# A change to a kernel

A Trainium2 kernel in Tile. Each change is traced through the code before it is run; then its result is given, and at the end why.

## The inputs

From the reference program:

~~~python
D_MODEL = 1024
BATCH = 1
SEQ = 512
DEPTH = 2
N_BRANCHES = 4
BRANCH_WIDTH = 256
HEAD_DIM = 64
N_HEADS = BRANCH_WIDTH // HEAD_DIM
N_IDX_HEADS = 4
IDX_DIM = 32
TOPK_MAX = 256
CONV_WIDTH = 3
CHUNK = 128
N_GROUPS = 4
GROUP_DIM = BRANCH_WIDTH // N_GROUPS
Q_BLOCK = 128
PLE_DIM = 256
ROPE_THETA = 10000.0
EPS = 1e-6
IDX_W_SCALE = (N_IDX_HEADS * IDX_DIM) ** -0.5
IN_SPLITS = (
    BRANCH_WIDTH, BRANCH_WIDTH, BRANCH_WIDTH,
    N_IDX_HEADS * IDX_DIM, IDX_DIM, N_IDX_HEADS,
    BRANCH_WIDTH, BRANCH_WIDTH, BRANCH_WIDTH,
    BRANCH_WIDTH, BRANCH_WIDTH, BRANCH_WIDTH,
    BRANCH_WIDTH, BRANCH_WIDTH,
    N_BRANCHES * BRANCH_WIDTH,
    N_BRANCHES * D_MODEL,
)
IN_COLS = sum(IN_SPLITS)
kernel_name = "hybrid_dsa_conv_stickbreak_gmlp_block"
_first_inputs = setup_inputs
_narrow_inputs = setup_inputs
~~~

The reference program's inputs, by name, type and shape:

~~~text
x: float32 [1, 512, 1024]
p: float32 [2, 1, 512, 256]
positions: int32 [1, 512]
g_pre: float32 [2, 1024]
w_in: float32 [2, 1024, 8100]
conv_w: float32 [2, 3, 256]
conv_b: float32 [2, 256]
ln_g: float32 [2, 256]
ln_b: float32 [2, 256]
w_spatial: float32 [2, 4, 128, 128]
b_spatial: float32 [2, 4, 128]
b_merge: float32 [2, 4096]
w_branch: float32 [2, 4, 256, 1024]
w_out: float32 [2, 1024, 1024]
g_post: float32 [2, 1024]
w_ple: float32 [2, 256, 1024]
w_ple_gate: float32 [2, 1024, 1024]
~~~

## The kernel

This version passes the check below. Parts that the changes do not touch are left out, as marked.

~~~python
import math
from collections import deque
from contextlib import ExitStack
import numpy as np
import concourse.bass as bass
import concourse.tile as tile
from concourse import mybir
from concourse._compat import with_exitstack
from concourse.masks import make_identity
F32 = mybir.dt.float32
F32R = mybir.dt.float32r
I32 = mybir.dt.int32
AF = mybir.ActivationFunctionType
ALU = mybir.AluOpType
L = 2
S = 512
D = 1024
P = 128
NT = S // P
KT = D // P
W = 256
PLE = 256
# ... lines 23 to 26 left out
QK_SCALE = 64 ** -0.5
MASKED = -3.0e38
TAKEN = -3.4028234663852886e38
BETWEEN = -3.2e38
FAR = -1.0e30
OFF = {}
_o = 0
for _n, _w in (("aq", 256), ("ak", 256), ("av", 256), ("iq", 128), ("ik", 32), ("iw", 4),
               ("bb", 256), ("bc", 256), ("bx", 256), ("cq", 256), ("ck", 256), ("cv", 256),
               ("du", 256), ("dv", 256), ("gate", 1024), ("merge", 4096)):
    OFF[_n] = (_o, _w)
    _o += _w
def _span(name, i=0, n=None):
    o, w = OFF[name]
    n = w if n is None else n
    return list(range(o + i, o + i + n))
# ... lines 43 to 132 stand in the diff
        return (pool or psa).tile([P, 512], F32, tag="ps", name=name)
    offs, o = [], 0
    for l in range(L):
        for kind, n, arg in PLAN:
            offs.append((o, n))
            o += P * n
    total = len(offs)
    raws, halves = {}, {}
    state = {"load": 0, "split": 0, "use": 0}
    def load_to(i):
# ... lines 143 to 149 stand in the diff
    def load(dst, src):
        with tc.issue_after(state["last"]):
            nc.sync.dma_start(dst, src)
        return dst
    def split_to(i):
        while state["split"] < min(i, total):
# ... lines 156 to 163 stand in the diff
            halves[k] = (h, lo)
            state["split"] += 1
    def chunk():
        k = state["use"]
        split_to(k + 1 + AHEAD)
        load_to(k + 1 + AHEAD + RAWB)
        state["use"] += 1
        return halves.pop(k)
    def mm3(ps, a, b, start, stop, **kw):
        (ah, al), (bh, bl) = a, b
        nc.tensor.matmul(ps, ah, bh, start=start, stop=False, **kw)
        nc.tensor.matmul(ps, ah, bl, start=False, stop=False, **kw)
        nc.tensor.matmul(ps, al, bh, start=False, stop=stop, **kw)
    def split(h, lo, src, scale=None):
        if scale is None:
            A.copy(h, src)
            V.tensor_tensor(lo, src, h.bitcast(F32), op=ALU.subtract)
# ... lines 181 to 186 stand in the diff
            q = bg[key]
            while c > 0 and q:
                try:
                    next(q[0])
                    c -= 1
                except StopIteration:
                    q.popleft()
    def drain(key):
        tick(**{key: 1 << 30})
# ... lines 196 to 198 left out
        for hf in range(2):
# ... lines 200 to 202 left out
    ident = consts.tile([P, P], F32, name="ident")
# ... lines 204 to 209 left out
    nc.gpsimd.dma_start(freq, bass.AP(tensor=inv_freq.tensor, offset=inv_freq.offset, ap=[[0, P], [1, 48]]))
    cos64 = consts.tile([P, NT, 2, 32], F32, name="cos64")
    sin64 = consts.tile([P, NT, 2, 32], F32, name="sin64")
    cos32 = consts.tile([P, NT, 2, 16], F32, name="cos32")
    sin32 = consts.tile([P, NT, 2, 16], F32, name="sin32")
    tri = consts.tile([P, P], F32R, name="tri")
    ones = consts.tile([P, P], F32R, name="ones")
# ... lines 217 to 223 stand in the diff
        V.tensor_copy(tri, up)
        V.memset(bias0, 0.0)
        G.affine_select(out=bias0, in_=bias0, pattern=[[-1, P]], compare_op=ALU.is_ge, fill=FAR, base=0, channel_multiplier=1)
        posf = sm("posf", NT)
        V.tensor_copy(posf, posi)
        ang = T("ang", (P, NT, 48))
# ... lines 230 to 234 left out
        V.tensor_scalar(turn, turn, big, None, op0=ALU.add)
        V.tensor_scalar(turn, turn, big, None, op0=ALU.subtract)
        c1 = 6.28125
        c2 = float(np.float32(math.floor((2 * math.pi - c1) * 2 ** 21) / 2 ** 21))
        c3 = float(np.float32(2 * math.pi - c1 - c2))
        for c in (c1, c2, c3):
            V.scalar_tensor_tensor(ang, turn, -c, ang, op0=ALU.mult, op1=ALU.add)
# ... lines 242 to 260 stand in the diff
            V.tensor_tensor(v, parts[0], parts[1], op=ALU.add)
            V.tensor_scalar(v, v, 1.0 / n, EPS, op0=ALU.mult, op1=ALU.add)
        else:
            V.tensor_scalar(v, parts[0], 1.0 / n, EPS, op0=ALU.mult, op1=ALU.add)
        G.tensor_tensor(v, v, neg_half, op=ALU.pow)
        return v
# ... lines 267 to 274 stand in the diff
    def norm_in(l, t, xs, gpre):
        ss = sm("ss", 2)
        for hf in range(2):
            j = T("junk")
            A.activation(j, xs[t, hf], AF.Square, accum_out=ss[:, hf:hf + 1])
        r = rstd_of([ss[:, 0:1], ss[:, 1:2]], D, "rs")
        for hf in range(2):
            h = T("h")
            V.scalar_tensor_tensor(h, xs[t, hf], r, gpre[:, hf * 512:(hf + 1) * 512], op0=ALU.mult, op1=ALU.mult)
            ps = bank("htr")
            for b in range(4):
                nc.tensor.transpose(ps[:, b * P:(b + 1) * P], h[:, b * P:(b + 1) * P], ident)
            sl = slice(t * P, (t + 1) * P)
# ... lines 288 to 322 stand in the diff
        norm_in(0, t, xin, gpre)
        if t == 0:
# ... lines 325 to 346 stand in the diff
            d3 = dst.rearrange("p (h f) -> p h f", h=heads)
            s3 = src.rearrange("p (h f) -> p h f", h=heads)
            c3 = cs[:, t].rearrange("p a f -> p (a f)")[:, None, :].to_broadcast([P, heads, 2 * half])
            V.tensor_tensor(d3, s3, c3, op=ALU.mult)
            tmp = T(name)[:, :n].rearrange("p (h f) -> p h f", h=heads)
# ... lines 352 to 355 left out
        def use_t1(t, ps):
            r = T("qkr")
            rope(r, ps, cos64, sin64, 8, t, "ropet")
            tp = bank("qktr")
            for b in range(4):
                nc.tensor.transpose(tp[:, b * P:(b + 1) * P], r[:, b * P:(b + 1) * P], ident)
            pv = tp.rearrange("p (b s) -> p b s", b=4)
# ... lines 363 to 365 left out
            sl = slice(t * P, (t + 1) * P)
            split(kT[0][:, :, sl], kT[1][:, :, sl], pv[:, 2:4])
        def use_t2(t, ps):
# ... lines 369 to 374 left out
            st = T("ist", (P, 5, 3, 32), F32R)
# ... lines 376 to 385 left out
            if t:
                tp = bank("iqtr")
# ... lines 388 to 395 left out
        def select(i):
# ... lines 397 to 400 left out
            cur = T("cur")
# ... lines 402 to 411 left out
            dg = cur[:, i * P:n]
            G.affine_select(out=dg, in_=dg, pattern=[[-1, P]], compare_op=ALU.is_ge, fill=MASKED, base=0, channel_multiplier=1)
            for r in range(ROUNDS):
                m8 = sm("m8", 8)
                V.max(m8, cur[:, :n])
                V.match_replace(cur[:, :n], m8, cur[:, :n], TAKEN)
                yield
            b = T("bias")
            V.tensor_scalar(b[:, :n], cur[:, :n], BETWEEN, FAR, op0=ALU.is_gt, op1=ALU.mult)
# ... lines 421 to 683 stand in the diff
            r = rstd_of([ssq[t][:, 0:1], ssq[t][:, 1:2]], D, "yrs")
            for hf in range(2):
                tmp = T("yt")
                V.scalar_tensor_tensor(tmp, y0[t] if hf == 0 else ps, r, gpost[:, hf * 512:(hf + 1) * 512], op0=ALU.mult, op1=ALU.mult)
                V.tensor_tensor(res[t, hf], res[t, hf], tmp, op=ALU.add)
# ... lines 689 to 697 stand in the diff
        for k in range(2):
            pr = T("praw")
            load(pr, p_t[l, :, k])
            q = (T("ph", dt=F32R), T("pl", dt=F32R))
# ... lines 702 to 708 stand in the diff
                s = slice(t * P, (t + 1) * P)
# ... lines 710 to 739 stand in the diff
    a = {k: np.asarray(v) for k, v in inputs.items()}
    f32 = np.float32
    half = lambda d: (np.float32(10000.0) ** (-np.arange(0, d, 2, dtype=f32) / f32(d))).astype(f32)
    arrays = {
        "w": lay_weights(a["w_in"], a["w_branch"], a["w_out"], a["w_ple"], a["w_ple_gate"]),
        "x": np.ascontiguousarray(a["x"][0]),
        "p_t": np.ascontiguousarray(a["p"][:, 0].transpose(0, 2, 1).reshape(L, 2, P, S).transpose(0, 2, 1, 3)),
        "pos": np.ascontiguousarray(a["positions"][0].reshape(NT, P).T),
        "inv_freq": np.concatenate([half(64), half(32)]),
        "rows": np.concatenate([a["g_pre"], a["g_post"], a["ln_g"], a["ln_b"]], axis=1),
# ... lines 750 to 758 stand in the diff
    aps = [nc.dram_tensor(k, v.shape, mybir.dt.from_np(v.dtype), kind="ExternalInput").ap() for k, v in ins.items()]
    o = nc.dram_tensor("out_0", (S, D), F32, kind="ExternalOutput").ap()
    with tile.TileContext(nc) as tc:
        hybrid_kernel(tc, *aps, o)
    r = run_bass_kernel_spmd(nc, [ins], core_ids=[0])
    return r.results[0]["out_0"].reshape(1, S, D)
~~~

## The check

Each version is built for the chip and then run in the instruction-level simulator with its race detector on. The run must end, and the outputs must be finite and agree with the reference within bounds. A version can fail by a data race, a semaphore race, a deadlock, NaN or inf, wrong values, a read of memory that it has not written, or a refusal by the build. The simulator fills memory that was never written with NaN and refuses most reads of bytes that still belong to an earlier tile. Tile gives a tile its slot at its first write; tiles of one tag take their slots in the order in which the code first writes them, while other ready work may be reordered; a deadlock over slots is found when the kernel is built.

## Change 1, to the kernel above

~~~diff
--- before.py
+++ after.py
@@ -43,90 +43,92 @@
 TGROUPS = {
     "T1": _span("aq") + _span("ak"),
     "T2": _span("av") + _span("iq") + _span("ik") + _span("iw"),
-    "T3": _span("du") + _span("dv"),
-    "T4": _span("gate", 768, 256) + _span("gate", 0, 256),
-    "T5": _span("cv") + _span("gate", 512, 256),
+    "CV": _span("cv"),
+    "DV": _span("dv"),
 }
-CCOLS = [_span("cq", 0, 128), _span("cq", 128, 128), _span("ck", 0, 128), _span("ck", 128, 128)]
-BCOLS = [_span(n, 128 * c, 128) if n != "gate" else _span("gate", 256 + 128 * c, 128)
-         for c in range(2) for n in ("bc", "bx", "bb", "gate")]
-MERGES = (3, 0, 1, 2)
+CCOLS = {(n, c): _span(n, P * c, P) for n in ("cq", "ck", "bb", "bc", "bx", "du") for c in range(2)}
+CCOLS.update({(f"gate{n}", c): _span("gate", W * n + P * c, P) for n in range(4) for c in range(2)})
+MERGES = (3, 1, 2, 0)
+def tiles_of(cols):
+    return 4 if cols <= 256 else 2
 def chunk_plan():
     plan = []
     def tgroup(name, cols):
-        for c in range(4):
-            plan.append(("t", 2 * cols, (name, c)))
-    def merge(n):
-        for dt in range(8):
-            plan.append(("m", KT * P + 2 * P, (n, dt)))
-    for g in ("T1", "T2", "T3", "T4"):
-        tgroup(g, len(TGROUPS[g]))
-    merge(3)
-    for c in range(4):
-        plan.append(("c", KT * P, ("C", c)))
-    tgroup("T5", 512)
-    merge(0)
-    for c in range(8):
-        plan.append(("c", KT * P, ("B", c)))
-    merge(1)
-    merge(2)
+        n = tiles_of(cols)
+        for c in range(KT // n):
+            plan.append(("t", n * cols, (name, c)))
+    def ccols(*names):
+        for a in names:
+            plan.append(("c", KT * P, a))
+    def both(n):
+        return [(n, 0), (n, 1)]
+    tgroup("T1", 512)
+    ccols(*both("cq"), *both("ck"))
+    tgroup("CV", 256)
+    tgroup("T2", 420)
+    for c in range(2):
+        ccols(("bc", c), ("bx", c), ("bb", c))
+    ccols(*both("du"))
+    tgroup("DV", 256)
+    for n in MERGES:
+        ccols(*both(f"gate{n}"))
+    for n in MERGES:
+        for h in range(2):
+            plan.append(("w", 1024, (n, h)))
+            for dt in range(4 * h, 4 * h + 4):
+                plan.append(("c", KT * P, (f"merge{n}", dt)))
     for h in range(2):
         tgroup(f"Y{h}", 512)
     for h in range(2):
-        plan.append(("p", 1024, ("PLE", h)))
-    for h in range(2):
+        plan.append(("p", 1024, h))
         tgroup(f"G{h}", 512)
     return plan
 PLAN = chunk_plan()
 def lay_weights(w_in, w_branch, w_out, w_ple, w_ple_gate):
     parts = []
+    def rows_in(a):
+        return a.reshape(-1, P, a.shape[1]).transpose(1, 0, 2).reshape(P, -1)
     for l in range(L):
         for kind, n, arg in PLAN:
             if kind == "t":
                 g, c = arg
-                rows = slice(256 * c, 256 * c + 256)
-                if g in TGROUPS:
-                    cols = TGROUPS[g]
-                    src = w_in[l][rows][:, cols]
-                elif g[0] == "Y":
-                    h = int(g[1])
-                    src = w_out[l][rows, 512 * h:512 * h + 512]
-                else:
-                    h = int(g[1])
-                    src = w_ple_gate[l][rows, 512 * h:512 * h + 512]
-                a = src.reshape(2, P, -1).transpose(1, 0, 2).reshape(P, -1)
+                h = slice(512 * int(g[1]), 512 * int(g[1]) + 512) if g[0] in "YG" else None
+                src = w_in[l][:, TGROUPS[g]] if h is None else (w_out if g[0] == "Y" else w_ple_gate)[l][:, h]
+                r = P * tiles_of(src.shape[1])
+                a = rows_in(src[r * c:r * c + r])
             elif kind == "c":
-                cols = (CCOLS if arg[0] == "C" else BCOLS)[arg[1]]
-                a = w_in[l][:, cols].reshape(KT, P, P).transpose(1, 0, 2).reshape(P, -1)
-            elif kind == "p":
-                h = arg[1]
-                a = w_ple[l][:, 512 * h:512 * h + 512].reshape(2, P, 512).transpose(1, 0, 2).reshape(P, -1)
+                g, c = arg
+                cols = CCOLS[arg] if arg in CCOLS else _span("merge", D * int(g[5]) + P * c, P)
+                a = rows_in(w_in[l][:, cols])
+            elif kind == "w":
+                a = rows_in(w_branch[l][arg[0]][:, 512 * arg[1]:512 * arg[1] + 512])
             else:
-                b, dt = arg
-                o = OFF["merge"][0] + 1024 * b + P * dt
-                g = w_in[l][:, o:o + P].reshape(KT, P, P).transpose(1, 0, 2).reshape(P, -1)
-                wb = w_branch[l][b][:, P * dt:P * dt + P].reshape(2, P, P).transpose(1, 0, 2).reshape(P, -1)
-                a = np.concatenate([g, wb], axis=1)
+                a = rows_in(w_ple[l][:, 512 * arg:512 * arg + 512])
             assert a.shape == (P, n)
             parts.append(np.ascontiguousarray(a).reshape(-1))
     return np.concatenate(parts)
 @with_exitstack
-def hybrid_kernel(ctx: ExitStack, tc: tile.TileContext, w, x, p_t, pos, inv_freq, rows, small, ws_t, out):
+def hybrid_kernel(ctx: ExitStack, tc: tile.TileContext, w, x, p_t, pos, inv_freq, rows, small, ws_t, b_sp, out):
     nc = tc.nc
     V, A, G = nc.vector, nc.scalar, nc.gpsimd
     consts = ctx.enter_context(tc.tile_pool(name="consts", bufs=1))
-    hpool = ctx.enter_context(tc.tile_pool(name="hpool", bufs=1))
     stream = ctx.enter_context(tc.tile_pool(name="stream", bufs=1))
-    fpool = ctx.enter_context(tc.tile_pool(name="fpool", bufs=FB))
+    qpool = ctx.enter_context(tc.tile_pool(name="qpool", bufs=QB))
     tpool = ctx.enter_context(tc.tile_pool(name="tpool", bufs=TB))
     spool = ctx.enter_context(tc.tile_pool(name="spool", bufs=SB))
-    psm = ctx.enter_context(tc.tile_pool(name="psm", bufs=4, space=bass.MemoryType.PSUM))
-    psa = ctx.enter_context(tc.tile_pool(name="psa", bufs=4, space=bass.MemoryType.PSUM))
+    psm = ctx.enter_context(tc.tile_pool(name="psm", bufs=MB, space=bass.MemoryType.PSUM))
+    psa = ctx.enter_context(tc.tile_pool(name="psa", bufs=8 - MB, space=bass.MemoryType.PSUM))
     dram = ctx.enter_context(tc.tile_pool(name="dram", bufs=1, space=bass.MemoryType.DRAM))
     def T(name, shape=(P, 512), dt=F32):
         return tpool.tile(list(shape), dt, tag="t", name=name)
-    def Fq(name, shape=(P, 2, 512), dt=F32):
-        return fpool.tile(list(shape), dt, tag="f", name=name)
+    def Q(name, dt=F32R):
+        return qpool.tile([P, 4, S], dt, tag="q", name=name)
+    def halves_cm(name):
+        q = Q(name)
+        return q[:, 0:2], q[:, 2:4]
+    def halves_tm(name):
+        q = Q(name).rearrange("p (a k) (b f) -> p a (k b) f", a=2, b=2)
+        return q[:, 0], q[:, 1]
     def sm(name, n, dt=F32):
         return spool.tile([P, n], dt, tag="s", name=name)
     def bank(name, pool=None):
@@ -143,7 +145,7 @@
         while state["load"] < min(i, total):
             k = state["load"]
             o, n = offs[k]
-            r = stream.tile([P, 1280], F32, tag="raw", name=f"raw{k}", bufs=RAWB)
+            r = stream.tile([P, 1024], F32, tag="raw", name=f"raw{k}", bufs=RAWB)
             state["last"] = nc.sync.dma_start(r[:, :n], bass.AP(tensor=w.tensor, offset=w.offset + o, ap=[[n, P], [1, n]])).ins
             raws[k] = r
             state["load"] += 1
@@ -156,8 +158,8 @@
             k = state["split"]
             load_to(k + 1)
             n = offs[k][1]
-            h = stream.tile([P, 1280], F32R, tag="wh", name=f"wh{k}", bufs=WB)
-            lo = stream.tile([P, 1280], F32R, tag="wl", name=f"wl{k}", bufs=WB)
+            h = stream.tile([P, 1024], F32R, tag="wh", name=f"wh{k}", bufs=WB)
+            lo = stream.tile([P, 1024], F32R, tag="wl", name=f"wl{k}", bufs=WB)
             r = raws.pop(k)
             A.copy(h[:, :n], r[:, :n])
             V.tensor_tensor(lo[:, :n], r[:, :n], h[:, :n].bitcast(F32), op=ALU.subtract)
@@ -181,6 +183,14 @@
         else:
             A.mul(h, src, scale)
             V.scalar_tensor_tensor(lo, src, scale, h.bitcast(F32), op0=ALU.mult, op1=ALU.subtract)
+    tables = {"set": None, "prev": None, "last": None}
+    SETS = {AF.Sin: "sin", AF.Exp: "exp", AF.Ln: "exp", AF.Silu: "silu", AF.Tanh: "exp"}
+    def act(out, in_, func, **kw):
+        if tables["last"] is None:
+            tables["last"] = A.activation(out, in_, func, **kw).ins
+            return
+        with tc.issue_after(tables["last"]):
+            tables["last"] = A.activation(out, in_, func, **kw).ins
     bg = {"a": deque(), "b": deque()}
     def tick(**n):
         for key, c in n.items():
@@ -217,7 +227,7 @@
     bias0 = consts.tile([P, P], F32, name="bias0")
     def make_consts():
         one = T("one")[:, :P]
-        V.memset(one, 1.0)
+        V.memset(one, -1.0)
         V.tensor_copy(ones, one)
         up = T("up")[:, :P]
         G.affine_select(out=up, in_=one, pattern=[[-1, P]], compare_op=ALU.is_ge, fill=0.0, base=0, channel_multiplier=1)
@@ -242,19 +252,20 @@
         lim = 3.1415925
         V.tensor_scalar(ang, ang, lim, -lim, op0=ALU.min, op1=ALU.max)
         sn = T("sn", (P, NT, 48))
-        A.activation(sn, ang, AF.Sin)
+        act(sn, ang, AF.Sin)
         V.tensor_scalar(turn, ang, -1.0, None, op0=ALU.mult)
         V.tensor_tensor(ang, ang, turn, op=ALU.max)
         V.tensor_scalar(ang, ang, -1.0, float(np.float32(math.pi / 2)), op0=ALU.mult, op1=ALU.add)
         cs = T("cs", (P, NT, 48))
-        A.activation(cs, ang, AF.Sin)
+        act(cs, ang, AF.Sin)
         for ct, st, s in ((cos64, sin64, slice(0, 32)), (cos32, sin32, slice(32, 48))):
             for hf in range(2):
                 V.tensor_copy(ct[:, :, hf], cs[:, :, s])
             V.tensor_scalar(st[:, :, 0], sn[:, :, s], -1.0, None, op0=ALU.mult)
             V.tensor_copy(st[:, :, 1], sn[:, :, s])
-    def row(l, o, n, name, pool_tile):
-        return load(pool_tile, bass.AP(tensor=rows.tensor, offset=rows.offset + l * 2560 + o, ap=[[0, P], [1, n]]))
+    def row(l, o, name):
+        t = spool.tile([P, D], F32, tag="row", name=name, bufs=2)
+        return load(t, bass.AP(tensor=rows.tensor, offset=rows.offset + l * 2560 + o, ap=[[0, P], [1, D]]))
     def rstd_of(parts, n, name):
         v = sm(name, 1)
         if len(parts) > 1:
@@ -267,8 +278,7 @@
     hT = {}
     def new_hT(l):
         for q in range(2):
-            hT[q] = (hpool.tile([P, 4, S], F32R, tag=f"hh{q}", name=f"hh{l}_{q}"),
-                     hpool.tile([P, 4, S], F32R, tag=f"hl{q}", name=f"hl{l}_{q}"))
+            hT[q] = (Q(f"hh{q}"), Q(f"hl{q}"))
     def hk(kt, s=slice(0, S)):
         h, lo = hT[kt // 4]
         return h[:, kt % 4, s], lo[:, kt % 4, s]
@@ -288,35 +298,28 @@
             pv = ps.rearrange("p (b s) -> p b s", b=4)
             split(hT[hf][0][:, :, sl], hT[hf][1][:, :, sl], pv)
     def tgroup(lhs, cols, use, ticks):
-        cs = [chunk() for _ in range(4)]
+        n = tiles_of(cols)
+        cs = [chunk() for _ in range(KT // n)]
         for t in range(NT):
             ps = bank("tg", psm)
             for kt in range(KT):
-                h, lo = cs[kt // 2]
-                k = kt % 2
-                mm3(ps[:, :cols], lhs(kt, t), (h[:, k * cols:(k + 1) * cols], lo[:, k * cols:(k + 1) * cols]), kt == 0, kt == KT - 1)
+                h, lo = cs[kt // n]
+                s = slice(kt % n * cols, kt % n * cols + cols)
+                mm3(ps[:, :cols], lhs(kt, t), (h[:, s], lo[:, s]), kt == 0, kt == KT - 1)
             use(t, ps)
             tick(**ticks)
     def ccol(use, ticks):
         h, lo = chunk()
         ps = bank("cc", psm)
         for kt in range(KT):
-            mm3(ps, (h[:, kt * P:(kt + 1) * P], lo[:, kt * P:(kt + 1) * P]), hk(kt), kt == 0, kt == KT - 1)
+            s = slice(kt * P, (kt + 1) * P)
+            mm3(ps, (h[:, s], lo[:, s]), hk(kt), kt == 0, kt == KT - 1)
         use(ps)
         tick(**ticks)
     def hlhs(kt, t):
         return hk(kt, slice(t * P, (t + 1) * P))
-    def back_transpose(o_view, oT, s0, nt, name):
-        ps = bank(name)
-        pv = ps.rearrange("p (c t s) -> p c t s", c=2, t=2)
-        for t in range(nt):
-            for c in range(2):
-                nc.tensor.transpose(pv[:, c, t, :], o_view[:, t, c * P:(c + 1) * P], ident)
-        n = nt * P
-        src = ps.rearrange("p (c s) -> p c s", c=2)[:, :, :n]
-        split(oT[0][:, :, s0:s0 + n], oT[1][:, :, s0:s0 + n], src)
     xdram = dram.tile([S, D], F32, name="xdram")
-    gpre = row(0, 0, D, "gpre", Fq("gpre0", (P, D)))
+    gpre = row(0, 0, "gpre")
     split_to(1)
     new_hT(0)
     for t in range(NT):
@@ -325,22 +328,18 @@
             make_consts()
     xin = None
     for l in range(L):
-        prm = spool.tile([P, 44], F32, tag="prm", name="prm", bufs=2)
+        prm = spool.tile([P, 40], F32, tag="prm", name="prm", bufs=2)
         load(prm, small[l])
         conv_w = lambda c, i: prm[:, 3 * c + i:3 * c + i + 1]
         conv_b = lambda c: prm[:, 6 + c:7 + c]
         b_merge = lambda n, dt: prm[:, 8 + 8 * n + dt:9 + 8 * n + dt]
-        b_sp = lambda g: prm[:, 40 + g:41 + g]
-        lnp = T("lnp", (P, 512))
-        row(l, 2048, 512, "ln", lnp)
-        ws = T("ws", (P, 4, P))
-        load(ws, ws_t[l])
-        kT = (Fq("kTh", dt=F32R), Fq("kTl", dt=F32R))
-        va = (Fq("vah", (P, NT, W), F32R), Fq("val", (P, NT, W), F32R))
+        V.tensor_scalar(prm[:, 8:40], prm[:, 8:40], 0.5, None, op0=ALU.mult)
+        kT = halves_cm("kT")
+        va = halves_tm("va")
         ikT = T("ikT", dt=F32R)
-        gates = {n: Fq(f"gate{n}", (P, NT, W)) for n in (3, 0)}
+        gates = {}
         qT, iqT, iws, bias, qkr = {}, {}, {}, {}, {}
-        oT = {}
+        oT, raw = {}, {}
         def rope(dst, src, cs, sn, heads, t, name):
             half = cs.shape[-1]
             n = heads * 2 * half
@@ -421,263 +420,258 @@
             bias[i] = b
         def attend(i):
             n = (i + 1) * P
+            sl = slice(i * P, n)
             av = bank("av")
-            sums = sm("sums", 4)
-            for h in range(4):
-                b0, c = 64 * (h % 2), h // 2
-                rs = slice(b0, b0 + 64)
-                ps = bank("lg")
-                mm3(ps[:, :n], (qT[i][rs, 0, c], qT[i][rs, 1, c]), (kT[0][rs, c, :n], kT[1][rs, c, :n]), True, True)
-                pr = T("pr")
-                mx = sm("mx", 1)
-                V.tensor_tensor_reduce(out=pr[:, :n], in0=ps[:, :n], in1=bias[i][:, :n], scale=1.0, scalar=TAKEN,
-                                       op0=ALU.add, op1=ALU.max, accum_out=mx)
-                V.tensor_scalar(mx, mx, -1.0, None, op0=ALU.mult)
-                A.activation(pr[:, :n], pr[:, :n], AF.Exp, bias=mx, accum_out=sums[:, h:h + 1])
-                yield
-                tp = bank("ptr")
-                for j in range(i + 1):
-                    nc.tensor.transpose(tp[:, j * P:(j + 1) * P], pr[:, j * P:(j + 1) * P], ident)
-                pt = (T("pth", dt=F32R), T("ptl", dt=F32R))
-                split(pt[0][:, :n], pt[1][:, :n], tp[:, :n])
-                hs = slice(h * 64, h * 64 + 64)
-                for j in range(i + 1):
-                    js = slice(j * P, (j + 1) * P)
-                    mm3(av[:, hs], (pt[0][:, js], pt[1][:, js]), (va[0][:, j, hs], va[1][:, j, hs]), j == 0, j == i)
-                yield
-            inv = sm("inv", 4)
-            V.reciprocal(inv, sums)
-            o = T("oa")[:, :W]
-            V.tensor_tensor(o.rearrange("p (h f) -> p h f", h=4), av[:, :W].rearrange("p (h f) -> p h f", h=4),
-                            inv[:, :, None].to_broadcast([P, 4, 64]), op=ALU.mult)
-            V.tensor_tensor(o, o, gates[0][:, i], op=ALU.mult)
+            for c in range(2):
+                prs = []
+                for b in range(2):
+                    rs = slice(64 * b, 64 * b + 64)
+                    ps = bank("lg")
+                    mm3(ps[:, :n], (qT[i][rs, 0, c], qT[i][rs, 1, c]), (kT[0][rs, c, :n], kT[1][rs, c, :n]), True, True)
+                    pr = T("pr")
+                    mx, total = sm("mx", 1), sm("total", 1)
+                    V.tensor_tensor_reduce(out=pr[:, :n], in0=ps[:, :n], in1=bias[i][:, :n], scale=1.0, scalar=TAKEN,
+                                           op0=ALU.add, op1=ALU.max, accum_out=mx)
+                    V.tensor_scalar(mx, mx, -1.0, None, op0=ALU.mult)
+                    act(pr[:, :n], pr[:, :n], AF.Exp, bias=mx, accum_out=total)
+                    V.reciprocal(total, total)
+                    V.tensor_scalar(pr[:, :n], pr[:, :n], total, None, op0=ALU.mult)
+                    prs.append(pr)
+                    yield
+                for j0 in range(0, i + 1, 2):
+                    js = range(j0, min(j0 + 2, i + 1))
+                    tp = bank("ptr")
+                    for j in js:
+                        for b in range(2):
+                            o = (2 * (j - j0) + b) * P
+                            nc.tensor.transpose(tp[:, o:o + P], prs[b][:, j * P:(j + 1) * P], ident)
+                    w = 2 * P * len(js)
+                    pt = (T("pth", dt=F32R), T("ptl", dt=F32R))
+                    split(pt[0][:, :w], pt[1][:, :w], tp[:, :w])
+                    for j in js:
+                        o = slice(2 * (j - j0) * P, 2 * (j - j0 + 1) * P)
+                        cs = slice(c * P, (c + 1) * P)
+                        mm3(av[:, c * 256:(c + 1) * 256], (va[0][:, j, cs], va[1][:, j, cs]), (pt[0][:, o], pt[1][:, o]), j == 0, j == i)
+                    yield
+            o = T("oa")[:, :W].rearrange("p (c s) -> p c s", c=2)
+            for c in range(2):
+                for b in range(2):
+                    rs = slice(64 * b, 64 * b + 64)
+                    s = (2 * c + b) * P
+                    V.tensor_tensor(o[rs, c], av[rs, s:s + P], gates[c][rs, sl], op=ALU.mult)
             if 0 not in oT:
-                oT[0] = (Fq("oTah", dt=F32R), Fq("oTal", dt=F32R))
-            back_transpose(o[:, None, :], oT[0], i * P, 1, "oatr")
+                oT[0] = halves_cm("oTa")
+            split(oT[0][0][:, :, sl], oT[0][1][:, :, sl], o)
             yield
-        tgroup(hlhs, 512, use_t1, {})
-        tgroup(hlhs, 420, use_t2, {})
         def run_select():
             for i in range(NT):
                 yield from select(i)
         def run_attend():
+            while 1 not in gates:
+                yield
             for i in range(NT):
-                while i not in bias:
-                    yield
                 yield from attend(i)
-        bg["a"].append(run_select())
-        du = Fq("du", (P, NT, W))
-        vn = (Fq("vnh", (P, NT, W), F32R), Fq("vnl", (P, NT, W), F32R))
-        wsT = (T("wsh", (P, 4, P), F32R), T("wsl", (P, 4, P), F32R))
-        G.affine_select(out=ws, in_=ws, pattern=[[0, 4], [1, P]], compare_op=ALU.is_ge, fill=0.0, base=0, channel_multiplier=-1)
-        split(wsT[0], wsT[1], ws)
-        def use_t3(t, ps):
-            A.copy(du[:, t], ps[:, 0:W])
-            st = sm("bst", 6)
-            V.bn_stats(st, ps[:, W:2 * W])
-            mv = sm("bag", 2)
-            V.bn_aggr(mv, st)
-            r = rstd_of([mv[:, 1:2]], 1, "lnr")
-            vf = T("vf")[:, :W]
-            V.tensor_scalar(vf, ps[:, W:2 * W], mv[:, 0:1], r, op0=ALU.subtract, op1=ALU.mult)
-            V.tensor_tensor(vf, vf, lnp[:, 0:W], op=ALU.mult)
-            V.tensor_tensor(vf, vf, lnp[:, W:2 * W], op=ALU.add)
-            split(vn[0][:, t], vn[1][:, t], vf)
-        tgroup(hlhs, 512, use_t3, {"a": 3})
-        oT[3] = (Fq("oTdh", dt=F32R), Fq("oTdl", dt=F32R))
-        def mix(hf):
-            ps = bank("mix")
-            ts = slice(2 * hf, 2 * hf + 2)
-            for g in range(4):
-                gs = slice(64 * g, 64 * g + 64)
-                mm3(ps[:, g * P:(g + 1) * P], (wsT[0][:, g], wsT[1][:, g]), (vn[0][:, ts, gs], vn[1][:, ts, gs]), True, True)
-            o = T("od", (P, 2, W))
-            for g in range(4):
-                gs = slice(64 * g, 64 * g + 64)
-                V.scalar_tensor_tensor(o[:, :, gs], ps[:, g * P:(g + 1) * P].rearrange("p (t f) -> p t f", t=2), b_sp(g),
-                                       du[:, ts, gs], op0=ALU.add, op1=ALU.mult)
-            V.tensor_tensor(o, o, gates[3][:, ts], op=ALU.mult)
-            back_transpose(o, oT[3], 256 * hf, 2, "odtr")
-        def use_t4(t, ps):
-            A.activation(gates[3][:, t], ps[:, 0:W], AF.Silu)
-            A.activation(gates[0][:, t], ps[:, W:2 * W], AF.Silu)
-            if t % 2:
-                mix(t // 2)
-        tgroup(hlhs, 512, use_t4, {"a": 3})
-        bg["b"].append(run_attend())
-        m = {}
-        mT = {}
-        def merge(n, ticks):
-            first, last = n == MERGES[0], n == MERGES[-1]
-            late = None
-            def finish(dt, h, lo, g):
-                ps = bank("z", psm)
-                o = KT * P
-                for k in range(2):
-                    s = slice(o + k * P, o + (k + 1) * P)
-                    mm3(ps, (h[:, s], lo[:, s]), (oT[n][0][:, k], oT[n][1][:, k]), k == 0, k == 1)
-                if first:
-                    m[dt] = T(f"m{dt}")
-                    V.tensor_tensor(m[dt], ps, g, op=ALU.mult)
-                else:
-                    V.tensor_tensor(g, ps, g, op=ALU.mult)
-                    V.tensor_tensor(m[dt], m[dt], g, op=ALU.add)
-                if last:
-                    if dt % 2 == 0:
-                        mT[dt // 2] = (Fq(f"mh{dt}", dt=F32R), Fq(f"ml{dt}", dt=F32R))
-                    split(mT[dt // 2][0][:, dt % 2], mT[dt // 2][1][:, dt % 2], m[dt])
-            for dt in range(8):
-                h, lo = chunk()
-                ps = bank("mg", psm)
-                for kt in range(KT):
-                    mm3(ps, (h[:, kt * P:(kt + 1) * P], lo[:, kt * P:(kt + 1) * P]), hk(kt), kt == 0, kt == KT - 1)
-                g = T("g")
-                A.activation(g, ps, AF.Sigmoid, bias=b_merge(n, dt))
-                if late:
-                    finish(*late)
-                late = (dt, h, lo, g)
-                tick(**ticks)
-            finish(*late)
-        merge(3, {"a": 4, "b": 3})
-        oT.pop(3)
-        cq = (Fq("cqh", dt=F32R), Fq("cql", dt=F32R))
-        ck = (Fq("ckh", dt=F32R), Fq("ckl", dt=F32R))
-        for c in range(4):
-            dst, sc = ((cq, QK_SCALE), (ck, None))[c // 2]
-            ccol(lambda ps: split(dst[0][:, c % 2], dst[1][:, c % 2], ps, sc), {"a": 4, "b": 3})
-        vc = (Fq("vch", (P, NT, W), F32R), Fq("vcl", (P, NT, W), F32R))
-        gates[2] = Fq("gate2", (P, NT, W))
-        def use_t5(t, ps):
-            split(vc[0][:, t], vc[1][:, t], ps[:, 0:W])
-            A.activation(gates[2][:, t], ps[:, W:2 * W], AF.Silu)
-        tgroup(hlhs, 512, use_t5, {"a": 4, "b": 3})
-        drain("a")
-        drain("b")
+        def pair(name):
+            return T(name + "h", dt=F32R), T(name + "l", dt=F32R)
+        tgroup(hlhs, 512, use_t1, {})
+        cq = halves_cm("cq")
+        ck = halves_cm("ck")
+        for dst, sc in ((cq, QK_SCALE), (ck, None)):
+            for c in range(2):
+                ccol(lambda ps: split(dst[0][:, c], dst[1][:, c], ps, sc), {})
+        vc = halves_tm("vc")
         UNITS = ([(0, 0)], [(1, 0)], [(2, 0), (3, 256)])
         WIDTH = (512, 384, 384)
+        where = {j: (u, c0) for u, bl in enumerate(UNITS) for j, c0 in bl}
+        def diagonal(x, u):
+            for j, c0 in UNITS[u]:
+                dg = x[:, c0:c0 + P]
+                G.affine_select(out=dg, in_=dg, pattern=[[1, P]], compare_op=ALU.is_gt, fill=0.0, base=0, channel_multiplier=-1)
         def stick():
-            oc = Fq("oc", (P, NT, W))
-            where = {j: (u, c0) for u, bl in enumerate(UNITS) for j, c0 in bl}
-            for h in range(4):
-                rs = slice(64 * (h % 2), 64 * (h % 2) + 64)
-                c = h // 2
-                z, sp, sh = {}, {}, {}
-                for u in (2, 1, 0):
-                    ps = bank("cz")
-                    for j, c0 in UNITS[u]:
-                        nn = S - j * P
-                        ks = slice(j * P, (j + 1) * P)
-                        mm3(ps[:, c0:c0 + nn], (ck[0][rs, c, ks], ck[1][rs, c, ks]),
-                            (cq[0][rs, c, j * P:], cq[1][rs, c, j * P:]), True, True)
-                    n = WIDTH[u]
-                    z[u], sp[u] = T("cz"), T("csp")
-                    A.copy(z[u][:, :n], ps[:, :n])
-                    A.activation(sp[u][:, :n], ps[:, :n], AF.Abs)
+            with tc.issue_after(tables["last"]):
+                tables["last"] = A.preload_act_table_set("natural_log_exp_and_others").ins
+            for c in range(2):
+                oc = T("oc")
+                for b in range(2):
+                    rs = slice(64 * b, 64 * b + 64)
+                    z, sh = {}, {}
+                    for u in (2, 1, 0):
+                        n = WIDTH[u]
+                        ps = bank("cz")
+                        for j, c0 in UNITS[u]:
+                            ks = slice(j * P, (j + 1) * P)
+                            mm3(ps[:, c0:c0 + S - j * P], (ck[0][rs, c, ks], ck[1][rs, c, ks]),
+                                (cq[0][rs, c, j * P:], cq[1][rs, c, j * P:]), True, True)
+                        z[u], sp = T("cz"), T("csp")
+                        A.copy(z[u][:, :n], ps[:, :n])
+                        A.activation(sp[:, :n], ps[:, :n], AF.Abs)
+                        act(sp[:, :n], sp[:, :n], AF.Exp, scale=-1.0)
+                        act(sp[:, :n], sp[:, :n], AF.Ln, bias=1.0)
+                        V.scalar_tensor_tensor(sp[:, :n], z[u][:, :n], 0.0, sp[:, :n], op0=ALU.max, op1=ALU.add)
+                        diagonal(sp, u)
+                        sh[u] = pair("sp")
+                        split(sh[u][0][:, :n], sh[u][1][:, :n], sp[:, :n])
+                        yield
+                    av = bank("cav")
+                    cs = slice(c * P, (c + 1) * P)
+                    for u in range(3):
+                        n = WIDTH[u]
+                        ps = bank("cs")
+                        for j, c0 in UNITS[u]:
+                            nn = S - j * P
+                            for i in range(j, NT):
+                                ui, ci = where[i]
+                                off = (i - j) * P
+                                ni = S - i * P
+                                for q in range(2):
+                                    nc.tensor.matmul(ps[:, c0 + off:c0 + nn], tri if i == j else ones,
+                                                     sh[ui][q][:, ci:ci + ni], start=(i == j and q == 0), stop=(i == NT - 1 and q == 1))
+                        w = z[u]
+                        V.tensor_tensor(w[:, :n], w[:, :n], ps[:, :n], op=ALU.add)
+                        act(w[:, :n], w[:, :n], AF.Exp)
+                        diagonal(w, u)
+                        wh, wl = pair("cw")
+                        split(wh[:, :n], wl[:, :n], w[:, :n])
+                        for j, c0 in UNITS[u]:
+                            s = slice(c0, c0 + S - j * P)
+                            mm3(av[:, j * P:], (vc[0][:, j, cs], vc[1][:, j, cs]), (wh[:, s], wl[:, s]), j == 0, j == NT - 1)
+                        yield
+                    A.copy(oc[rs], av[rs])
                     yield
-                for u in (2, 1, 0):
-                    n = WIDTH[u]
-                    A.activation(sp[u][:, :n], sp[u][:, :n], AF.Exp, scale=-1.0)
-                for u in (2, 1, 0):
-                    n = WIDTH[u]
-                    A.activation(sp[u][:, :n], sp[u][:, :n], AF.Ln, bias=1.0)
-                    V.scalar_tensor_tensor(sp[u][:, :n], z[u][:, :n], 0.0, sp[u][:, :n], op0=ALU.max, op1=ALU.add)
-                    for j, c0 in UNITS[u]:
-                        dg = sp[u][:, c0:c0 + P]
-                        G.affine_select(out=dg, in_=dg, pattern=[[1, P]], compare_op=ALU.is_gt, fill=0.0, base=0, channel_multiplier=-1)
-                    sh[u] = (T("sph", dt=F32R), T("spl", dt=F32R))
-                    split(sh[u][0][:, :n], sh[u][1][:, :n], sp[u][:, :n])
-                    yield
-                for u in (2, 1, 0):
-                    n = WIDTH[u]
-                    ps = bank("cs")
-                    for j, c0 in UNITS[u]:
-                        nn = S - j * P
-                        for i in range(j, NT):
-                            ui, ci = where[i]
-                            off = (i - j) * P
-                            ni = S - i * P
-                            for q in range(2):
-                                nc.tensor.matmul(ps[:, c0 + off:c0 + nn], tri if i == j else ones,
-                                                 sh[ui][q][:, ci:ci + ni], start=(i == j and q == 0), stop=(i == NT - 1 and q == 1))
-                    V.tensor_tensor(z[u][:, :n], z[u][:, :n], ps[:, :n], op=ALU.subtract)
-                    for j, c0 in UNITS[u]:
-                        dg = z[u][:, c0:c0 + P]
-                        G.affine_select(out=dg, in_=dg, pattern=[[1, P]], compare_op=ALU.is_gt, fill=FAR, base=0, channel_multiplier=-1)
-                    yield
-                wt = {}
-                for u in (2, 1, 0):
-                    n = WIDTH[u]
-                    A.activation(z[u][:, :n], z[u][:, :n], AF.Exp)
-                    wt[u] = (T("cwh", dt=F32R), T("cwl", dt=F32R))
-                    split(wt[u][0][:, :n], wt[u][1][:, :n], z[u][:, :n])
-                    yield
-                av = bank("cav")
-                hs = slice(64 * h, 64 * h + 64)
-                for i in range(NT):
-                    for j in range(i + 1):
-                        u, c0 = where[j]
-                        s = slice(c0 + (i - j) * P, c0 + (i - j + 1) * P)
-                        mm3(av[:, i * 64:(i + 1) * 64], (wt[u][0][:, s], wt[u][1][:, s]), (vc[0][:, j, hs], vc[1][:, j, hs]), j == 0, j == i)
-                V.tensor_tensor(oc[:, :, hs], av[:, :W].rearrange("p (t f) -> p t f", t=NT), gates[2][:, :, hs], op=ALU.mult)
-                yield
-            oT[2] = (Fq("oTch", dt=F32R), Fq("oTcl", dt=F32R))
-            for hf in range(2):
-                back_transpose(oc[:, 2 * hf:2 * hf + 2], oT[2], 256 * hf, 2, "octr")
-                yield
-        bg["a"].append(stick())
-        merge(0, {"a": 4})
-        oT.pop(0)
-        oT[1] = (Fq("oTbh", dt=F32R), Fq("oTbl", dt=F32R))
+                raw[2, c] = oc
+        bg["b"].append(stick())
+        tgroup(hlhs, 256, lambda t, ps: split(vc[0][:, t], vc[1][:, t], ps[:, :W]), {"b": 2})
+        tgroup(hlhs, 420, use_t2, {"b": 3})
+        bg["a"].append(run_select())
+        bg["a"].append(run_attend())
         cur = {}
         def use_bc(ps):
             cur["c"] = T("bc")
             A.copy(cur["c"], ps)
         def use_bx(ps):
-            y = Fq("by", (P, S + 2))
-            V.memset(y[:, 0:2], 0.0)
-            V.tensor_tensor(y[:, 2:], ps, cur["c"], op=ALU.mult)
-            c = cur["n"]
+            y, t = cur["c"], T("bt")
+            V.tensor_tensor(y, ps, y, op=ALU.mult)
+            V.tensor_scalar(t, y, conv_w(c, 2), None, op0=ALU.mult)
+            for i in (1, 0):
+                d = 2 - i
+                V.scalar_tensor_tensor(t[:, d:], y[:, :S - d], conv_w(c, i), t[:, d:], op0=ALU.mult, op1=ALU.add)
+            cur["c"] = t
+        def use_bb(ps):
             t = cur["c"]
-            V.tensor_scalar(t, y[:, 0:S], conv_w(c, 0), None, op0=ALU.mult)
-            V.scalar_tensor_tensor(t, y[:, 1:S + 1], conv_w(c, 1), t, op0=ALU.mult, op1=ALU.add)
-            V.scalar_tensor_tensor(t, y[:, 2:S + 2], conv_w(c, 2), t, op0=ALU.mult, op1=ALU.add)
-        def use_bb(ps):
-            V.scalar_tensor_tensor(cur["c"], cur["c"], conv_b(cur["n"]), ps, op0=ALU.add, op1=ALU.mult)
-        def use_bg(ps):
-            g = T("bg")
-            A.activation(g, ps, AF.Silu)
-            V.tensor_tensor(g, g, cur["c"], op=ALU.mult)
-            c = cur["n"]
-            split(oT[1][0][:, c], oT[1][1][:, c], g)
+            V.scalar_tensor_tensor(t, t, conv_b(c), ps, op0=ALU.add, op1=ALU.mult)
+            raw[1, c] = t
         for c in range(2):
-            cur["n"] = c
-            for f in (use_bc, use_bx, use_bb, use_bg):
-                ccol(f, {"a": 4})
-        merge(1, {"a": 4})
-        drain("a")
-        oT.pop(1)
+            for f in (use_bc, use_bx, use_bb):
+                ccol(f, {"a": 4, "b": 3})
+        du = [T(f"du{c}") for c in range(2)]
+        for c in range(2):
+            ccol(lambda ps: A.copy(du[c], ps), {"a": 4, "b": 3})
+        lnp = load(T("lnp"), bass.AP(tensor=rows.tensor, offset=rows.offset + l * 2560 + 2048, ap=[[0, P], [1, 512]]))
+        ws = load(T("ws", (P, 4, P)), ws_t[l])
+        bsp = T("bsp")[:, :W].rearrange("p (c s) -> p c s", c=2)
+        for c in range(2):
+            load(bsp[:, c], bass.AP(tensor=b_sp.tensor, offset=b_sp.offset + (4 * l + 2 * c) * P, ap=[[P, 2], [0, 64], [1, P]]))
+        G.affine_select(out=ws, in_=ws, pattern=[[0, 4], [1, P]], compare_op=ALU.is_ge, fill=0.0, base=0, channel_multiplier=-1)
+        wsT = (T("wsh", (P, 4, P), F32R), T("wsl", (P, 4, P), F32R))
+        split(wsT[0], wsT[1], ws)
+        vn = halves_tm("vn")
+        def use_dv(t, ps):
+            st = sm("bst", 6)
+            V.bn_stats(st, ps[:, :W])
+            mv = sm("bag", 2)
+            V.bn_aggr(mv, st)
+            r = rstd_of([mv[:, 1:2]], 1, "lnr")
+            vf = T("vf")[:, :W]
+            V.tensor_scalar(vf, ps[:, :W], mv[:, 0:1], r, op0=ALU.subtract, op1=ALU.mult)
+            V.tensor_tensor(vf, vf, lnp[:, 0:W], op=ALU.mult)
+            V.tensor_tensor(vf, vf, lnp[:, W:2 * W], op=ALU.add)
+            split(vn[0][:, t], vn[1][:, t], vf)
+        tgroup(hlhs, 256, use_dv, {"a": 4, "b": 3})
+        for c in range(2):
+            cs = slice(c * P, (c + 1) * P)
+            o = T("od")
+            for t0 in (0, 2):
+                ps = bank("mix")
+                for t in range(2):
+                    mm3(ps[:, t * 256:(t + 1) * 256], (vn[0][:, t0 + t, cs], vn[1][:, t0 + t, cs]),
+                        (wsT[0][:, 2 * c:2 * c + 2], wsT[1][:, 2 * c:2 * c + 2]), True, True)
+                for b in range(2):
+                    rs = slice(64 * b, 64 * b + 64)
+                    V.tensor_tensor(o[rs, t0 * P:(t0 + 2) * P].rearrange("p (t s) -> p t s", t=2),
+                                    ps[rs].rearrange("p (t b s) -> p t b s", t=2, b=2)[:, :, b],
+                                    bsp[rs, c][:, None, :].to_broadcast([64, 2, P]), op=ALU.add)
+            V.tensor_tensor(o, o, du[c], op=ALU.mult)
+            raw[3, c] = o
+        drain("b")
+        for n in MERGES:
+            for c in range(2):
+                g = T(f"gate{n}{c}")
+                ccol(lambda ps: act(g, ps, AF.Silu), {"a": 4, "b": 4})
+                if n == 0:
+                    gates[c] = g
+                else:
+                    V.tensor_tensor(g, g, raw.pop((n, c)), op=ALU.mult)
+                    oT[n, c] = pair("oT")
+                    split(*oT[n, c], g)
+        m = {}
+        mT = {}
+        def oTk(n, k):
+            return (oT[0][0][:, k], oT[0][1][:, k]) if n == 0 else oT[n, k]
+        def merge(n, ticks):
+            first, last = n == MERGES[0], n == MERGES[-1]
+            late = None
+            def finish(dt, wb, g):
+                ps = bank("z", psm)
+                for k in range(2):
+                    s = slice(k * 512 + dt % 4 * P, k * 512 + dt % 4 * P + P)
+                    mm3(ps, (wb[0][:, s], wb[1][:, s]), oTk(n, k), k == 0, k == 1)
+                if first:
+                    m[dt] = T(f"m{dt}")
+                    V.scalar_tensor_tensor(m[dt], g, 1.0, ps, op0=ALU.add, op1=ALU.mult)
+                else:
+                    V.scalar_tensor_tensor(g, g, 1.0, ps, op0=ALU.add, op1=ALU.mult)
+                    V.tensor_tensor(m[dt], m[dt], g, op=ALU.add)
+                if last:
+                    if dt % 4 == 0:
+                        mT[dt // 4] = (Q("mh"), Q("ml"))
+                    split(mT[dt // 4][0][:, dt % 4], mT[dt // 4][1][:, dt % 4], m[dt], 0.5)
+            for dt in range(8):
+                if dt % 4 == 0:
+                    wb = chunk()
+                h, lo = chunk()
+                ps = bank("mg", psm)
+                for kt in range(KT):
+                    s = slice(kt * P, (kt + 1) * P)
+                    mm3(ps, (h[:, s], lo[:, s]), hk(kt), kt == 0, kt == KT - 1)
+                g = T("g")
+                act(g, ps, AF.Tanh, bias=b_merge(n, dt), scale=0.5)
+                if late:
+                    finish(*late)
+                late = (dt, wb, g)
+                tick(**ticks)
+            finish(*late)
+        for n in MERGES:
+            if n == 0:
+                drain("a")
+            merge(n, {"a": 3})
         res = {}
         for t in range(NT):
             for hf in range(2):
                 res[t, hf] = T(f"res{t}{hf}")
                 src = x if l == 0 else xdram
                 load(res[t, hf], src[t * P:(t + 1) * P, hf * 512:(hf + 1) * 512])
-        merge(2, {})
-        oT.pop(2)
-        gpost = row(l, 1024, D, "gpost", Fq("gpost", (P, D)))
+        gpost = row(l, 1024, "gpost")
         y0, ssq = {}, {}
         def mlhs(kt, t):
             s = slice(t * P, (t + 1) * P)
-            return mT[kt // 2][0][:, kt % 2, s], mT[kt // 2][1][:, kt % 2, s]
+            return mT[kt // 4][0][:, kt % 4, s], mT[kt // 4][1][:, kt % 4, s]
         def use_y0(t, ps):
-            if t % 2 == 0:
-                pair = Fq(f"y{t}")
-                y0[t], y0[t + 1] = pair[:, 0], pair[:, 1]
+            y0[t] = T("y0")
             A.copy(y0[t], ps)
             ssq[t] = sm("ssq", 2)
             j = T("junk")
             A.activation(j, y0[t], AF.Square, accum_out=ssq[t][:, 0:1])
-        xT = {}
+        xT = {hf: (Q(f"xh{hf}"), Q(f"xl{hf}")) for hf in range(2)}
         def use_y1(t, ps):
             j = T("junk")
             A.activation(j, ps, AF.Square, accum_out=ssq[t][:, 1:2])
@@ -689,9 +683,8 @@
                 tp = bank("xtr")
                 for b in range(4):
                     nc.tensor.transpose(tp[:, b * P:(b + 1) * P], res[t, hf][:, b * P:(b + 1) * P], ident)
-                q = (T("xh", (P, 4, P), F32R), T("xl", (P, 4, P), F32R))
-                split(q[0], q[1], tp.rearrange("p (b s) -> p b s", b=4))
-                xT[t, hf] = q
+                s = slice(t * P, (t + 1) * P)
+                split(xT[hf][0][:, :, s], xT[hf][1][:, :, s], tp.rearrange("p (b s) -> p b s", b=4))
         tgroup(mlhs, 512, use_y0, {})
         tgroup(mlhs, 512, use_y1, {})
         pts = []
@@ -702,7 +695,7 @@
             split(q[0], q[1], pr)
             pts.append(q)
         ple = {}
-        for hf in range(2):
+        def project(hf):
             h, lo = chunk()
             for t in range(NT):
                 ps = bank("ple", psm)
@@ -710,30 +703,30 @@
                 for k in range(2):
                     cs = slice(512 * k, 512 * k + 512)
                     mm3(ps, (pts[k][0][:, s], pts[k][1][:, s]), (h[:, cs], lo[:, cs]), k == 0, k == 1)
-                if hf == 0:
-                    pair = Fq(f"ple{t}")
-                    ple[t, 0], ple[t, 1] = pair[:, 0], pair[:, 1]
-                A.copy(ple[t, hf], ps)
+                ple[t, hf] = T("ple")
+                A.mul(ple[t, hf], ps, 0.5)
         def xlhs(kt, t):
-            h, lo = xT[t, kt // 4]
-            return h[:, kt % 4], lo[:, kt % 4]
+            h, lo = xT[kt // 4]
+            s = slice(t * P, (t + 1) * P)
+            return h[:, kt % 4, s], lo[:, kt % 4, s]
         if l + 1 < L:
-            gpre = row(l + 1, 0, D, "gpre", Fq("gpre", (P, D)))
+            gpre = row(l + 1, 0, "gpre")
             new_hT(l + 1)
         def gate(hf):
             def use(t, ps):
                 g = T("pg")
-                A.activation(g, ps, AF.Sigmoid)
-                V.tensor_tensor(g, g, ple[t, hf], op=ALU.mult)
+                act(g, ps, AF.Tanh, scale=0.5)
+                V.scalar_tensor_tensor(g, g, 1.0, ple[t, hf], op0=ALU.add, op1=ALU.mult)
                 V.tensor_tensor(res[t, hf], res[t, hf], g, op=ALU.add)
                 dst = out if l + 1 == L else xdram
                 nc.sync.dma_start(dst[t * P:(t + 1) * P, hf * 512:(hf + 1) * 512], res[t, hf])
                 if hf and l + 1 < L:
                     norm_in(l + 1, t, res, gpre)
             return use
-        tgroup(xlhs, 512, gate(0), {})
-        tgroup(xlhs, 512, gate(1), {})
-FB, TB, SB, RAWB, WB, AHEAD = 15, 33, 24, 2, 3, 1
+        for hf in range(2):
+            project(hf)
+            tgroup(xlhs, 512, gate(hf), {})
+QB, TB, SB, RAWB, WB, AHEAD, MB = 10, 30, 24, 2, 5, 1, 4
 def kernel(**inputs):
     import concourse.bacc as bacc
     from concourse.bass_utils import run_bass_kernel_spmd
@@ -750,9 +743,9 @@
         "small": np.ascontiguousarray(np.concatenate([
             a["conv_w"].reshape(L, 3, 2, P).transpose(0, 3, 2, 1).reshape(L, P, 6),
             a["conv_b"].reshape(L, 2, P).transpose(0, 2, 1),
-            a["b_merge"].reshape(L, 32, P).transpose(0, 2, 1),
-            a["b_spatial"].transpose(0, 2, 1)], axis=2)),
+            a["b_merge"].reshape(L, 32, P).transpose(0, 2, 1)], axis=2)),
         "ws_t": np.ascontiguousarray(a["w_spatial"].transpose(0, 3, 1, 2)),
+        "b_sp": a["b_spatial"],
     }
     nc = bacc.Bacc("TRN2", target_bir_lowering=False, num_devices=1)
     ins = {f"in_{k}": v for k, v in arrays.items()}
~~~

### Trace

1. The diff in order.
 - Groups and plan: T3, T4 and T5 go; `CV`, `DV` and per-column `CCOLS` arrive; branch weights become "w" chunks of 1024.
 - `lay_weights`: packing through `rows_in`.
 - Pools: `hpool` and `fpool` become `qpool`, tag "q", QB=10, tiles [P,4,512]; `halves_cm` and `halves_tm` cut a tile into two parts.
 - Stream tiles narrow to 1024; WB=5; TB=30; MB=4.
 - `act`: table functions chained by `issue_after`; `preload_act_table_set` added.
 - Constants: `one` becomes -1.0, which feeds `ones` and `tri`; `row` moves to spool tag "row", 2 slots.
 - `tgroup`: chunk counts from `tiles_of`.
 - Prm is 40 wide; merge bias is halved for Tanh.
 - `attend`: output is transposed, gates are channel-major.
 - `stick`: rewritten, queued before the `CV` group.
 - Conv, gmlp, gates and merges: reordered; `b_sp` is loaded by DMA.
 - Tail: `xT` in Q tiles, ple halved.

2. Weight stream. `n = tiles_of(cols)`: 512 columns give 2 row tiles, 4 chunks of 1024; 420 give 4 chunks of 840; 256 give 4 row tiles, 2 chunks of 1024. `chunk_plan` emits `KT // n` chunks of the same sizes. Consumption runs T1, cq, ck, CV, T2, then bc/bx/bb per c, du, DV, gates, merges, Y, then PLE and G alternating, which is the plan's order. A 512 group holds 4 chunks and splits one ahead, 5 in all, equal to WB. In `merge` at dt=4 the old `wb`, the new `wb`, the current chunk and one ahead make 4 live. This place closes.

3. Space, per partition. Q: 10*8192=81920. T: 30*2048=61440. Stream: 2*4096+10*4096=49152. Rows: 8192. Sum 200704, plus prm 320 and about 768 of small tiles. The older pools took 32768+61440+67584+40960=202752 before their small tiles, with the same consts. The new sum is lower, so space is not a fault.

4. Sign of the constants. `V.memset(one, -1.0)` makes `tri` and `ones` negative, so the suffix sum arrives negated. The reader changed with it: `V.tensor_tensor(w[:, :n], w[:, :n], ps[:, :n], op=ALU.add)`. The diagonal is now zeroed after Exp by `diagonal(w, u)`, with the same strict comparison as before. The signs agree.

5. Tanh for sigmoid. Sigmoid(x) = 0.5*(tanh(x/2)+1). `act(g, ps, AF.Tanh, bias=b_merge(n, dt), scale=0.5)` takes a bias already halved by `V.tensor_scalar(prm[:, 8:40], ...)`; `finish` adds 1.0, and the final `split(..., m[dt], 0.5)` restores the half. In the ple path `A.mul(ple[t, hf], ps, 0.5)` does that. Both close.

6. Q slots. Written in order in layer 0: four hT, `kT` (use_t1), `cq`, `ck`, then `vc`, the eighth; then `va` ninth and `vn` tenth. `oTa` is written only after `1 in gates`, by which time `drain("b")` has traced the last uses of cq, ck and vc, and the mix has traced those of vn. mT needs 4 beside hT and oTa, 9 in all; xT with mT makes 8. Ten slots suffice on this count. In layer 0 the slot of `vc` has had no earlier tenant.

7. Does `stick` read only rows of `vc` that exist? It is queued by `bg["b"].append(stick())` before `tgroup(hlhs, 256, lambda t, ps: split(vc[0][:, t], vc[1][:, t], ps[:, :W]), {"b": 2})`. Each trip of `tgroup` runs `use(t, ps)` and then `tick(**ticks)`, and `tick` calls `next(q[0])` until c is used up, here twice.
 The yields for c=0, b=0: three in `for u in (2, 1, 0)`, three in `for u in range(3)`, one after the copy.
 - t=0: vc row 0 is written; step 1 does u=2 scores, step 2 does u=1.
 - t=1: row 1 is written; step 3 does u=0 scores, step 4 does second-phase u=0, whose matmul reads `vc[0][:, j, cs]` with j=0. Written.
 - t=2: row 2 is written; step 5 does u=1 and reads j=1. Written. Step 6 does u=2, and `UNITS[2]` is `[(2, 0), (3, 256)]`, so j=2 and then j=3.
 - t=3: only now does the lambda write row 3.
 Step 6 therefore issues `mm3(av[:, j * P:], (vc[0][:, j, cs], vc[1][:, j, cs]), ...)` for j=3 before any instruction writing row 3 has been traced.

8. Can something close that gap? `halves_tm` maps row 3 to k=1, b=1, its own 256 columns in each half, so rows 0 to 2 do not cover it. Tile orders accesses by their traced sequence: the later write of row 3 becomes a write after this read, which holds the write behind the matmul instead of supplying it. There is no `while` guard in `stick` like `while 1 not in gates` in `run_attend`. `bg["b"]` holds only this generator in layer 0, so both steps of each trip go to it. Nothing closes it: the stationary operand for j=3 is memory that no instruction has written, on every schedule. If the read were not refused, the value filled there would pass as NaN through `av[:, 384:]` into `oc`.

9. Remaining places. `A.copy(oc[rs], av[rs])` keeps the same partitions. `mix` reads `vn` after the whole DV group. `attend` has PSUM `av` columns 0 to 255 and 256 to 511 for c=0 and c=1; the c=0 group closes with j==i before c=1 starts, so a cleared bit loses no unfinished sum, consistent with the Trainium skill's PSUM page, on which clearing `has_written` leaves the data. In `cav`, `start` at j=0 covers all 512 columns and later j add to a suffix; that order is sound. T-slot pressure cannot be fully formed, since the lines that allocate qT and iqT are left out.

10. Weighing. Slots, space, signs and halving close. The read of `vc` row 3 in the sixth step of `stick`, at t=2 of the CV group, precedes its only writer and is certain in layer 0. The forecast is a read of never-written memory; its visible form could be NaN, and a slot deadlock elsewhere is a lesser possibility.

Verdict before the run: it reads memory that it has not written, or goes out of bounds (chance of passing: 4 in 100).

### Result

The version read memory that it had not written, or went out of bounds.

~~~text
RuntimeError: Attempt to read data for sbuf tensor vc_605 (id: 108) accessed memory that's uninitialized
~~~

## Trying a fix

Steps 7 and 8 found this: `vc_605` is the Q tile behind `vc`, and the uninitialized bytes are row 3, read by the sixth step of `stick` at t=2. One tick per trip leaves only `stick` step four, reading j=0, inside the group.

~~~diff
--- before.py
+++ after.py
@@ -541,5 +541,5 @@
                 raw[2, c] = oc
         bg["b"].append(stick())
-        tgroup(hlhs, 256, lambda t, ps: split(vc[0][:, t], vc[1][:, t], ps[:, :W]), {"b": 2})
+        tgroup(hlhs, 256, lambda t, ps: split(vc[0][:, t], vc[1][:, t], ps[:, :W]), {"b": 1})
         tgroup(hlhs, 420, use_t2, {"b": 3})
         bg["a"].append(run_select())
~~~

Steps one to three only make scores; the fourth comes after row 3 is traced, so every `vc` read follows its writer in both layers. After T2, 16 of 28 steps are done instead of 20, and `stick` ends in the fourth conv column. That keeps more T tiles live beside `select`. A slot deadlock there or in the merges, or wrong values once hidden, is the remaining risk. Chance of passing: 76 in 100.

The patched version passed the check.

The run confirms that a tick of one lets all of `vc` be written first; it was not run on a chip. It cures the fault and gives up four steps of `stick` under the `CV` group. The order rests on a count, so queuing `stick` after that group would be sturdier. Correct "leaves only `stick` step four": steps one to four run in the group, and step four alone reads `vc`. The slot deadlock that the forecast left open did not occur.

## Why change 1 failed

A read needs a write traced before it, since Tile orders accesses as they are traced and a later write cannot supply an earlier read. The rule comes from the code's order and the simulator's refusal. In the kernel before the change, the group with `use_t5` and two drains preceded `bg["a"].append(stick())`. A chip would be harmed too: the matmul would take stale bytes as weights (not run).

The trace in hindsight. The forecast before the run was right, by the real cause. Step 7 decided it, and step 8 closed the ways out.

Step 6's place for `vc`, the eighth of ten slots, holds by its own list, so its "In layer 0 the slot of `vc` has had no earlier tenant" holds as well.

Step 9 left T-slot pressure open because lines are left out; the patched version, with the same pools, built and passed. Step 10's "its visible form could be NaN" is settled: the simulator refused the read.

To carry over. When a background generator is queued before the loop that fills its input, count its yields per tick against the rows written so far, and check, for each row, that the step that first reads it comes after the row's write.
